# A change to a kernel

A Trainium2 kernel in Tile. Each change is traced through the code before it is run; then its result is given, and at the end why.

## The inputs

From the reference program:

~~~python
D_MODEL = 1024
BATCH = 1
SEQ = 2048
DEPTH = 2
GRID_W = 64
CTX_LEN = 256
EPS = 1e-6
N_DIR = 2
CONV_K = 3
SSD_HEADS = 6
SSD_HEAD_DIM = 64
SSD_GROUPS = 2
SSD_HPG = SSD_HEADS // SSD_GROUPS
SSD_STATE = 64
SSD_CHUNK = 128
SSD_WIDTH = SSD_HEADS * SSD_HEAD_DIM
GDN_HEADS = 4
GDN_HEAD_DIM = 64
GDN_CHUNK = 64
GDN_WIDTH = GDN_HEADS * GDN_HEAD_DIM
ATTN_Q_HEADS = 6
ATTN_KV_HEADS = 2
ATTN_GROUP = ATTN_Q_HEADS // ATTN_KV_HEADS
ATTN_HEAD_DIM = 64
ATTN_WIDTH = ATTN_Q_HEADS * ATTN_HEAD_DIM
ATTN_KV_WIDTH = ATTN_KV_HEADS * ATTN_HEAD_DIM
ATTN_BLOCK = 128
ROPE_THETA = 10000.0
D_MIX = SSD_WIDTH + GDN_WIDTH + ATTN_WIDTH
CONV_SPLITS = (SSD_WIDTH, SSD_GROUPS * SSD_STATE, SSD_GROUPS * SSD_STATE, GDN_WIDTH, GDN_WIDTH, GDN_WIDTH)
CONV_DIM = sum(CONV_SPLITS)
PROJ_SPLITS = (CONV_DIM, SSD_WIDTH, N_DIR * SSD_HEADS, GDN_WIDTH, N_DIR * GDN_HEADS, N_DIR * GDN_HEADS,
               ATTN_WIDTH, ATTN_KV_WIDTH, ATTN_KV_WIDTH, ATTN_WIDTH)
def setup_inputs(seed: int = 0) -> dict:
    key = jax.random.key(seed)
    ks = jax.random.split(key, 24)
    f32 = jnp.float32
    def nrm(k, shape, s):
        return jax.random.normal(k, shape, f32) * s
    def dt_bias_init(k, shape):
        dt = jnp.exp(jax.random.uniform(k, shape, f32, math.log(1e-3), math.log(1e-1)))
        return dt + jnp.log(-jnp.expm1(-dt))
    return {
        'x': nrm(ks[0], (BATCH, SEQ, D_MODEL), 1.0),
        'c': nrm(ks[1], (BATCH, D_MODEL), 1.0),
        'ctx': nrm(ks[2], (BATCH, CTX_LEN, D_MODEL), 1.0),
        'c_ctx': nrm(ks[3], (D_MODEL,), 1.0),
        'norm_w': 1.0 + nrm(ks[4], (DEPTH, D_MODEL), 0.02),
        'w_mod': nrm(ks[5], (DEPTH, D_MODEL, 3 * D_MODEL), D_MODEL ** -0.5),
        'b_mod': nrm(ks[6], (DEPTH, 3 * D_MODEL), 0.01),
        'w_in': nrm(ks[7], (DEPTH, D_MODEL, PROJ_DIM), D_MODEL ** -0.5),
        'conv_w': nrm(ks[8], (DEPTH, CONV_K, CONV_DIM), CONV_K ** -0.5),
        'conv_b': nrm(ks[9], (DEPTH, CONV_DIM), 0.01),
        'ssd_A_log': jnp.log(jax.random.uniform(ks[10], (DEPTH, N_DIR, SSD_HEADS), f32, 1.0, 16.0)),
        'ssd_dt_bias': dt_bias_init(ks[11], (DEPTH, N_DIR, SSD_HEADS)),
        'ssd_D': 1.0 + nrm(ks[12], (DEPTH, SSD_HEADS), 0.1),
        'ssd_norm_w': 1.0 + nrm(ks[13], (DEPTH, SSD_WIDTH), 0.02),
        'gdn_A_log': jnp.log(jax.random.uniform(ks[14], (DEPTH, N_DIR, GDN_HEADS), f32, 1.0, 16.0)),
        'gdn_dt_bias': dt_bias_init(ks[15], (DEPTH, N_DIR, GDN_HEADS)),
        'gdn_norm_w': 1.0 + nrm(ks[16], (DEPTH, GDN_HEAD_DIM), 0.02),
        'q_norm_w': 1.0 + nrm(ks[17], (DEPTH, ATTN_HEAD_DIM), 0.02),
        'k_norm_w': 1.0 + nrm(ks[18], (DEPTH, ATTN_HEAD_DIM), 0.02),
        'w_out': nrm(ks[19], (DEPTH, D_MIX, D_MODEL), D_MIX ** -0.5),
    }
def setup_inputs(seed=0):
    import zlib
    import numpy as np
    out = dict(_drawn_inputs(seed))
    spreads = {}
    factors = {'ctx': 3.143,
     'norm_w': 3.513,
     'b_mod': 3.564,
     'conv_b': 8.0,
     'ssd_D': 22.448,
     'ssd_norm_w': 14.906,
     'gdn_norm_w': 8.0,
     'q_norm_w': 8.0,
     'k_norm_w': 8.0}
    for name, (base, spread) in spreads.items():
        noise = np.random.default_rng([zlib.crc32(name.encode()), seed]).standard_normal(out[name].shape)
        drawn = base * np.exp(spread * noise) if base else spread * noise
        out[name] = jnp.asarray(drawn.astype(out[name].dtype))
    for name, factor in factors.items():
        out[name] = (out[name] * factor).astype(out[name].dtype)
    return out
~~~

## The kernel

This version passes the check below. Parts that the changes do not touch are left out, as marked.

~~~python
from contextlib import ExitStack
import numpy as np
import concourse.bass as bass
import concourse.tile as tile
from concourse import mybir
from concourse._compat import with_exitstack
F32 = mybir.dt.float32
F32R = mybir.dt.float32r
AF = mybir.ActivationFunctionType
ALU = mybir.AluOpType
AX = mybir.AxisListType
PSUM = bass.MemoryType.PSUM
DRAM = bass.MemoryType.DRAM
P = 128
D = 1024
KD = D // P
LC, LX = 256, 2048
NTOK = LC + LX
NT = NTOK // P
TC = LC // P
DEPTH = 2
EPS = 1e-6
# ... lines 23 to 30 left out
GT = 768
def rev(t):
    return TC - 1 - t if t < TC else NT + TC - 1 - t
def _consts():
    k = np.arange(P)
    kk, ii = k[:, None], k[None, :]
    same = (kk // 64) == (ii // 64)
    loc = np.arange(64)[None, :]
    kl = kk % 64
    parts = dict(
        ident=np.eye(P),
        suf=kk > ii, sub=kk < ii, lef=kk <= ii, geb=kk >= ii,
        guf=(kk > ii) & same, gub=(kk < ii) & same, glef=(kk <= ii) & same, ggeb=(kk >= ii) & same,
        cle=kl <= loc, cge=kl >= loc, clt=kl < loc, cgt=kl > loc,
        ones=np.ones((P, P)),
        par=(kk // 64) == np.arange(2)[None, :],
        two=(kk % 2) == np.arange(2)[None, :],
# ... lines 48 to 54 left out
    return off, np.concatenate(arrs, axis=1)
# ... lines 56 to 68 left out
def hybrid_kernel(ctx, tc, x, c, ctx_in, c_ctx, norm_w, w_mod, b_mod, w_in, conv_w, conv_b, ssd_A_log,
# ... lines 70 to 73 left out
    lay = ctx.enter_context(tc.tile_pool(reuse_waits="tile", name="lay", bufs=2))
    dram = ctx.enter_context(tc.tile_pool(name="dram", bufs=1, space=DRAM))
# ... lines 76 to 79 left out
    def cc(n):
        o, w = C_OFF[n]
        return cst[:, o:o + w]
    ident = cc("ident")
# ... lines 84 to 87 left out
    def rsqrt(out_ap, in_ap, n):
        nc.gpsimd.tensor_tensor(out=out_ap, in0=in_ap, in1=mhalf[:, :n], op=ALU.pow)
    sch = const.tile([P, KD, 4], F32R, name="sch")
    with tc.tile_pool(reuse_waits="tile", name="ini", bufs=1) as ini:
# ... lines 92 to 100 left out
    zn_d = dram.tile([NT, P, 640], F32, name="zn_d")
    zt_d = dram.tile([384, NTOK], F32, name="zt_d")
    qt_d = dram.tile([P, HQ, NTOK], F32, name="qt_d")
    pre_d = dram.tile([NT, P, 4, 4, 64], F32, name="pre_d")
# ... lines 105 to 110 left out
    o_d = dram.tile([NT, P, 256], F32, name="o_d")
# ... lines 112 to 114 left out
    mx_d = dram.tile([D, NTOK], F32, name="mx_d")
# ... lines 116 to 126 left out
    def layer_tiles():
        lv = lay.tile([P, 80], F32, name="lv")
# ... lines 129 to 132 left out
    def layer_vectors(l, L, ps=None):
        lv = L[0]
        with ExitStack() as vx:
# ... lines 136 to 147 left out
            pt = ps("ptv")
# ... lines 149 to 152 left out
    def layer_rows(l, L):
        lv, mod, rowv, qkw = L
# ... lines 155 to 161 left out
    def modulation(l, L, ps=None, parts=(0, 1), hook=None, wmp=None):
        lv, mod, rowv, qkw = L
# ... lines 164 to 166 left out
        with ExitStack() as vx:
# ... lines 168 to 172 left out
            for nb in (0, 2, 1, 3, 4, 5):
# ... lines 174 to 196 left out
                if nb < 4:
                    pt = ps("pmt")[:, 0:8]
                    for j in range(4):
                        nc.tensor.matmul(pt[:, 2 * j:2 * j + 2], mr[:, j * P:(j + 1) * P], two, start=True, stop=True)
                    mt = mod[nb % 2][:, 4 * (nb // 2):4 * (nb // 2) + 4, :]
# ... lines 202 to 206 left out
                else:
                    pt = ps("pmt")[0:2, :]
# ... lines 209 to 214 left out
    for l in range(DEPTH):
        last = l == DEPTH - 1
        if l == 0:
            L = layer_tiles()
            def first():
# ... lines 220 to 224 left out
        lv, mod, rowv, qkw = L
# ... lines 226 to 231 left out
        with ExitStack() as ax:
            xp = ax.enter_context(tc.tile_pool(reuse_waits="tile", name="xp", bufs=2))
            npool = ax.enter_context(tc.tile_pool(reuse_waits="tile", name="np", bufs=2))
# ... lines 235 to 237 left out
            cp = ax.enter_context(tc.tile_pool(reuse_waits="tile", name="cp", bufs=2))
            ptr = ax.enter_context(tc.tile_pool(reuse_waits="tile", name="ptr", bufs=3, space=PSUM))
# ... lines 240 to 248 left out
            def qk_tile(t, ps, h0, nh):
                W = nh * 64
                sq = npool.tile([P, 5, 64], F32, name="qsq", tag="qsq", bufs=1)
                nc.scalar.activation(out=sq[:, :nh, :].rearrange("p h d -> p (h d)"), in_=ps[:, :W], func=AF.Square)
                ss = npool.tile([P, 2, 5], F32, name="qss")
# ... lines 254 to 287 left out
                for a, b in ((0, 3), (3, 5)):
                    pt = ptr.tile([P, 4, P], F32R, name="ptq", tag="pt")
# ... lines 290 to 301 left out
            def prep(t0, tb):
                j = 1 if t0 + tb < TC else 0
                xs = []
                for u in range(2):
                    t = t0 + tb + u
                    xt = xp.tile([P, D], F32, name="xt", bufs=2)
                    nc.sync.dma_start(xt, src_tile(l, t))
                    sq = xp.tile([P, D], F32, name="sq", bufs=1)
                    ss = xp.tile([P, 2], F32, name="ss", bufs=4)
# ... lines 311 to 317 left out
                for k2 in range(KD // 2):
                    pt = ptr.tile([P, 2, 256], F32, name="pt")
# ... lines 320 to 346 left out
            for g, (t0, ntl) in enumerate(GRP):
                for bi, (kind, c0, w, arg) in enumerate(blocks):
# ... lines 349 to 394 left out
                    else:
                        for m in range(w // P):
                            ch = c0 // P + m
# ... lines 398 to 430 left out
                            if kind == "t":
                                nc.gpsimd.tensor_copy(halo[:, ch, :], raw[:, 768:770])
                                n0 = GT if g < 2 else GT + 1
# ... lines 434 to 448 left out
                                else:
                                    b0 = t0 * P - 1
                                    nc.sync.dma_start(cv_d[r0, b0:b0 + n0], th[:, :n0])
        with ExitStack() as bx:
# ... lines 453 to 459 left out
            def banks(nx, n):
                psx.close()
                psg[:] = [nx and psx.enter_context(tc.tile_pool(reuse_waits="tile", name="ps_x", bufs=nx, space=PSUM)),
                          psx.enter_context(tc.tile_pool(reuse_waits="tile", name="ps_g", bufs=n, space=PSUM)), 0]
            def slot(name):
                return psg[1].tile([P, 512], F32, name=name, tag="g")
# ... lines 466 to 499 left out
            def unit_main(h, q0, qn, k0t, k1t, st, sp=()):
# ... lines 501 to 503 left out
                pend = []
                def pv():
# ... lines 506 to 511 left out
                for kt in range(k0t, k1t):
                    ks = slice(kt * P, (kt + 1) * P)
                    pt = aslot("pst")
# ... lines 515 to 568 left out
            def attention():
# ... lines 570 to 572 left out
                mb = [unit_max(*un, st) for un, st in zip(big, sb)]
# ... lines 574 to 619 left out
            gp = gpx.enter_context(tc.tile_pool(reuse_waits="tile", name="gp", bufs=1))
            gqx = ExitStack()
            gq = gqx.enter_context(tc.tile_pool(reuse_waits="tile", name="gq", bufs=1))
            ot0 = TC if last else 0
# ... lines 624 to 631 left out
            kdc = gp.tile([P, NT, 2, 4], F32, name="kdc")
            dsc = gp.tile([P, NT, 2, 4], F32, name="dsc")
            def gating():
                with tc.tile_pool(reuse_waits="tile", name="gw", bufs=1) as gw:
                    xg = gw.tile([P, NT, 20], F32, name="xg")
                    nc.vector.tensor_tensor(out=xg, in0=gates[:, :, 0:20], in1=rowv[:, None, 0:20].to_broadcast([P, NT, 20]), op=ALU.add)
                    e = gw.tile([P, NT, 20], F32, name="e")
                    nc.scalar.activation(out=e, in_=xg, func=AF.Abs)
                    nc.scalar.activation(out=e, in_=e, func=AF.Exp, scale=-1.0)
                    u = gw.tile([P, NT, 20], F32, name="u")
                    nc.vector.tensor_scalar(out=u, in0=e, scalar1=2.0, scalar2=None, op0=ALU.add)
# ... lines 643 to 646 left out
                    w = gw.tile([P, NT * 20], F32, name="w")
                    nc.vector.tensor_tensor(out=w, in0=uf, in1=uf, op=ALU.mult)
                    p_ = gw.tile([P, NT * 20], F32, name="p_")
                    nc.vector.tensor_scalar(out=p_, in0=w, scalar1=1.0 / 17.0, scalar2=None, op0=ALU.mult)
                    for q in (15, 13, 11, 9, 7, 5, 3):
                        nc.vector.scalar_tensor_tensor(out=p_, in0=p_, scalar=1.0 / q, in1=w, op0=ALU.add, op1=ALU.mult)
                    nc.vector.scalar_tensor_tensor(out=p_, in0=p_, scalar=1.0, in1=uf, op0=ALU.add, op1=ALU.mult)
                    nc.vector.tensor_scalar(out=xf, in0=xf, scalar1=0.0, scalar2=None, op0=ALU.max)
                    nc.vector.scalar_tensor_tensor(out=sp.rearrange("p a b -> p (a b)"), in0=p_, scalar=2.0, in1=xf,
                                                   op0=ALU.mult, op1=ALU.add)
                    na = gw.tile([P, 20], F32, name="na")
                    nc.scalar.activation(out=na, in_=rowv[:, 20:40], func=AF.Exp)
                    nc.vector.tensor_scalar(out=na, in0=na, scalar1=-1.0, scalar2=None, op0=ALU.mult)
                    nc.vector.tensor_tensor(out=al, in0=sp, in1=na[:, None, :].to_broadcast([P, NT, 20]), op=ALU.mult)
                    nc.scalar.copy(out=alh, in_=al)
                    nc.vector.tensor_tensor(out=all_, in0=al, in1=alh.bitcast(F32), op=ALU.subtract)
                    nc.scalar.activation(out=be, in_=gates[:, :, 20:28], func=AF.Tanh, scale=0.5)
                    nc.vector.tensor_scalar(out=be, in0=be, scalar1=0.5, scalar2=0.5, op0=ALU.mult, op1=ALU.add)
                    def sums(mask, o, n):
                        pa = slot("pa")
                        nc.tensor.matmul(pa[:, 0:NT * n], mask, al[:, :, o:o + n], start=True, stop=True)
                        return pa[:, 0:NT * n].rearrange("p (t h) -> p t h", h=n)
                    eg = gw.tile([P, NT, 8], F32, name="eg")
                    for d, (m, m2) in enumerate((("glef", "guf"), ("ggeb", "gub"))):
                        ds_ = slice(4 * d, 4 * d + 4)
# ... lines 672 to 678 stand in the diff
                            if dst is eg_d:
                                nc.vector.tensor_copy(bi_.rearrange("p (h t) -> p h t", h=4), src[:, :, 4 * d:4 * d + 4].rearrange("p t h -> p h t"))
                            else:
                                nc.vector.tensor_copy(bi_.rearrange("p (t h) -> p t h", h=4), src[:, :, 4 * d:4 * d + 4])
                            pb = slot("pb")
                            nc.tensor.transpose(pb[0:72, 0:P], bi_, ident)
                            bt = gw.tile([72, P], F32, name="bt", bufs=2)
                            nc.vector.tensor_copy(bt, pb[0:72, 0:P])
                            if dst is eg_d:
                                nc.sync.dma_start(dst[d].rearrange("h t n -> (h t) n"), bt)
                            else:
                                for b in range(4):
                                    nc.sync.dma_start(dst[d, :, b % 2, b // 2], bt[:, 32 * b:32 * b + 32])
                    for ch in range(2):
# ... lines 693 to 699 stand in the diff
                        pv = sums(cc("ones"), o, 6)
                        for g in range(2):
                            hs = slice(g * 64, g * 64 + 64)
                            nc.scalar.activation(out=etg[hs, :, d, :], in_=pv[hs, :, 3 * g:3 * g + 3], func=AF.Exp)
                    nc.vector.tensor_tensor(out=dtd, in0=dtd, in1=sp[:, :, 0:12], op=ALU.mult)
            def ssd_states(S):
                with tc.tile_pool(reuse_waits="tile", name="sw1", bufs=2) as sw:
                    nc.gpsimd.memset(S[:, 0, :, :], 0.0)
                    for t in range(NT):
                        xb = sw.tile([P, 4, P], F32, name="xb")
                        nc.sync.dma_start(xb, cv_d[0:512, t * P:(t + 1) * P].rearrange("(m p) n -> p m n", p=P))
                        pt = slot("pt")
                        for m in range(4):
                            nc.tensor.transpose(pt[:, m * P:(m + 1) * P], xb[:, m, :], ident)
                        xn = sw.tile([P, 6, 64], F32, name="xn")
                        nc.scalar.copy(out=xn.rearrange("p h d -> p (h d)"), in_=pt[:, 0:384])
                        bn = sw.tile([P, P], F32, name="bn")
                        nc.vector.tensor_copy(bn, pt[:, 384:512])
                        if t >= ot0:
# ... lines 719 to 721 left out
                        nc.vector.tensor_tensor(out=xd[:, 1], in0=xn, in1=dtd[:, rev(t), 6:12, None].to_broadcast([P, 6, 64]), op=ALU.mult)
                        pst = slot("pst")
# ... lines 724 to 727 left out
                        if t < NT - 1:
                            nc.scalar.copy(out=S[:, t + 1, 0, :], in_=pst[:, 0:192])
                        if rev(t) < NT - 1:
                            nc.vector.tensor_copy(S[:, rev(t) + 1, 1, :], pst[:, 192:384])
                    for p in range(NT - 1):
                        tm = sw.tile([P, 6, 64], F32, name="tm", bufs=1)
                        nc.vector.tensor_tensor(out=tm, in0=S[:, p].rearrange("p a (h d) -> p (a h) d", d=64),
                                                in1=etg[:, p].rearrange("p a h -> p (a h)")[:, :, None].to_broadcast([P, 6, 64]), op=ALU.mult)
                        sv = S[:, p + 1].rearrange("p a n -> p (a n)")
                        nc.vector.tensor_tensor(out=sv, in0=sv, in1=tm.rearrange("p h d -> p (h d)"), op=ALU.add)
            def ssd_out(S):
                with tc.tile_pool(reuse_waits="tile", name="sw2", bufs=2) as sw:
                    def front(t):
                        tr = rev(t)
# ... lines 742 to 745 left out
                        zz = sw.tile([P, 384], F32, name="zz")
                        nc.sync.dma_start(zz, zn_d[t, :, 0:384])
                        m1 = sw.tile([P, 6, P], F32, name="m1")
                        nc.gpsimd.tensor_tensor(out=m1, in0=cc("geb")[:, None, :].to_broadcast([P, 6, P]),
# ... lines 750 to 758 left out
                        for g in range(2):
                            hs = slice(g * 64, g * 64 + 64)
# ... lines 761 to 787 left out
                    def middle(t, xn, zz, wq, yf, y2):
# ... lines 789 to 791 left out
                        nc.vector.tensor_tensor(out=yf, in0=py[:, 0:384], in1=yf, op=ALU.add)
                        nc.gpsimd.tensor_tensor(out=yf, in0=yf, in1=zz, op=ALU.mult)
                        sq = sw.tile([P, 2], F32, name="sq")
                        nc.scalar.activation(out=y2, in_=yf, func=AF.Square, accum_out=sq[:, 0:1])
                        nc.vector.tensor_scalar(out=sq[:, 0:1], in0=sq[:, 0:1], scalar1=1.0 / 384, scalar2=4 * EPS, op0=ALU.mult, op1=ALU.add)
                        rsqrt(sq[:, 1:2], sq[:, 0:1], 1)
                        nc.vector.tensor_scalar(out=yf, in0=yf, scalar1=sq[:, 1:2], scalar2=None, op0=ALU.mult)
                        return t, yf
                    def back(t, yf):
                        pt = slot("pt")
                        mt = sw.tile([P, 3, P], F32, name="mt", bufs=1)
                        for m in range(3):
                            nc.tensor.transpose(pt[:, m * P:(m + 1) * P], yf[:, m * P:(m + 1) * P], ident)
                        for m in range(3):
                            nc.scalar.activation(out=mt[:, m, :], in_=pt[:, m * P:(m + 1) * P], func=AF.Copy, scale=lv[:, 76 + m:77 + m])
                        nc.sync.dma_start(mx_d[0:384, t * P:(t + 1) * P].rearrange("(m p) n -> p m n", p=P), mt)
                    cur = front(ot0)
                    for t in range(ot0, NT):
                        mid = middle(*cur)
                        if t + 1 < NT:
                            cur = front(t + 1)
# ... lines 813 to 815 left out
            def bcm(n):
                return cc(n)[:, None, :].to_broadcast([P, 4, 64])
            def gdn_pre(rq, tiles, gw):
                def front(t):
                    tr = rev(t)
                    tsl = slice(t * P, (t + 1) * P)
                    wo_ = t >= ot0
                    kq = gw.tile([P, 2, 2, P], F32, name="kq")
                    kv_ = gw.tile([P, 4, P], F32, name="kv_")
                    nc.sync.dma_start(kv_, cv_d[896:1408, tsl].rearrange("(m p) n -> p m n", p=P))
                    if wo_:
                        nc.sync.dma_start(kq[:, 1], cv_d[640:896, tsl].rearrange("(m p) n -> p m n", p=P))
                    nq = 4 if wo_ else 0
                    pt = slot("ptg")
                    if wo_:
                        for m in range(2):
                            nc.tensor.transpose(pt[:, m * P:(m + 1) * P], kq[:, 1, m, :], ident)
                    for m in range(2):
                        nc.tensor.transpose(pt[:, 256 + m * P:384 + m * P], kv_[:, m, :], ident)
                    sq = gw.tile([P, 8, 64], F32, name="sqg")
                    c0 = 256 - nq * 64
                    nc.scalar.activation(out=sq[:, 4 - nq:8, :].rearrange("p h d -> p (h d)"), in_=pt[:, c0:512], func=AF.Square)
                    ss = gw.tile([P, 2, 8], F32, name="ssg")
                    nc.vector.tensor_reduce(ss[:, 0, 4 - nq:8], sq[:, 4 - nq:8, :], axis=AX.X, op=ALU.add)
# ... lines 840 to 846 stand in the diff
                    rg = gw.tile([P, 2, 2, 4, 64], F32R, name="rg")
                    for i, (m_, r_, c_) in enumerate((("cle", t, 12), ("cge", tr, 16))):
                        for a, av in enumerate((alh, all_)):
                            nc.gpsimd.tensor_tensor(out=rg[:, i, a], in0=bcm(m_), in1=bch(av[:, r_, c_:c_ + 4].bitcast(F32)), op=ALU.mult)
                    pd = slot("pdg")
                    for i, m_ in enumerate(("guf", "gub")):
                        for a in range(2):
                            nc.tensor.matmul(pd[:, 0:256], maskr[m_], rg[:, i, a].rearrange("p h n -> p (h n)"), start=(i + a == 0), stop=(i + a == 2))
                    ee = gw.tile([P, 4, 64], F32, name="eeg")
                    nc.scalar.activation(out=ee.rearrange("p h n -> p (h n)"), in_=pd[:, 0:256], func=AF.Exp)
                    return t, kq, kv_, pre, ee
                def back(t, kq, kv_, pre, ee):
                    tsl = slice(t * P, (t + 1) * P)
                    wo_ = t >= ot0
                    pv = slot("ptv")
                    for m in range(2):
                        nc.tensor.transpose(pv[:, m * P:(m + 1) * P], kv_[:, 2 + m, :], ident)
                        nc.tensor.transpose(pv[:, 256 + m * P:384 + m * P], pre[:, 3, 2 * m:2 * m + 2, :].rearrange("p h d -> p (h d)"), ident)
                    nc.scalar.copy(out=pre[:, 2].rearrange("p h d -> p (h d)"), in_=pv[:, 0:256])
                    nc.scalar.copy(out=kq[:, 0].rearrange("p m n -> p (m n)"), in_=pv[:, 256:512])
                    nk = 2 if wo_ else 1
                    nc.sync.dma_start(kt_d[0:nk * 256, tsl].rearrange("(m p) n -> p m n", p=P), kq[:, 0:nk].rearrange("p k m n -> p (k m) n"))
                    for a in range(2):
                        pg = slot("pg")
                        hs = slice(a * 64, a * 64 + 64)
                        for ch in range(2):
                            cs = slice(ch * 64, ch * 64 + 64)
                            for m in range(2):
                                nk = 2 if wo_ else 1
                                nc.tensor.matmul(pg[cs, m * P:m * P + nk * 64], kq[hs, 0, m, cs], kq[hs, 0:nk, m, cs],
# ... lines 877 to 883 left out
                    k0 = 0 if wo_ else 1
                    nc.sync.dma_start(pre_d[t, :, k0:4], pre[:, k0:4])
# ... lines 886 to 889 left out
                cur = front(tiles[0])
                for i, t in enumerate(tiles):
                    prv = cur
                    if i + 1 < len(tiles):
                        cur = front(tiles[i + 1])
                    back(*prv)
            def gdn_solve(t0, ntl):
                np_ = ntl * 16
                with tc.tile_pool(reuse_waits="tile", name="gs", bufs=1, side="right") as gs:
                    N = gs.tile([P, 32, 32], F32, name="N")
                    B = gs.tile([P, 2, 32], F32, name="B")
                    X = gs.tile([P, 2, 32, 32], F32, name="X")
                    tm = gs.tile([P, 2, 256], F32, name="tmg")
                    nc.sync.dma_start(N[:np_].rearrange("p j i -> p (j i)"), cd_d[t0:t0 + ntl].rearrange("t a c h j i -> (t a c h) (j i)"))
                    for d in range(2):
                        nc.sync.dma_start(X[:, d].rearrange("p a b -> p (a b)"), eye_in)
# ... lines 906 to 908 left out
                    nc.vector.tensor_tensor(out=N[:np_], in0=N[:np_], in1=B[:np_, 0, :, None].to_broadcast([np_, 32, 32]), op=ALU.mult)
                    for m in range(31, 0, -1):
                        n = 32 - m
                        tv = tm[:np_, 0, 0:m * n].rearrange("p (a b) -> p a b", b=n)
                        nc.vector.tensor_tensor(out=tv, in0=N[:np_, 0:m, m:m + 1].to_broadcast([np_, m, n]),
                                                in1=X[:np_, 0, m:m + 1, m:32].to_broadcast([np_, m, n]), op=ALU.mult)
                        nc.vector.tensor_tensor(out=X[:np_, 0, 0:m, m:32], in0=X[:np_, 0, 0:m, m:32], in1=tv, op=ALU.subtract)
                    for m in range(31):
                        n, r = m + 1, 31 - m
                        tv = tm[:np_, 1, 0:r * n].rearrange("p (a b) -> p a b", b=n)
                        nc.gpsimd.tensor_tensor(out=tv, in0=M[:np_, m + 1:32, m:m + 1].to_broadcast([np_, r, n]),
                                            in1=X[:np_, 1, m:m + 1, 0:n].to_broadcast([np_, r, n]), op=ALU.mult)
                        nc.gpsimd.tensor_tensor(out=X[:np_, 1, m + 1:32, 0:n], in0=X[:np_, 1, m + 1:32, 0:n], in1=tv, op=ALU.subtract)
                    for d, T in enumerate((N, M)):
                        nc.vector.tensor_tensor(out=X[:np_, d], in0=X[:np_, d], in1=B[:np_, d:d + 1, :].to_broadcast([np_, 32, 32]), op=ALU.mult)
# ... lines 924 to 929 stand in the diff
                b0 = (slice(64, 96), slice(32, 64))
# ... lines 931 to 947 stand in the diff
                        xu = xf[u % 2]
                        xt = gw.tile([P, 2, 4, 32], F32, name="xt_")
                        kq = gw.tile([P, 2, 4, P], F32, name="kqc")
                        er = gw.tile([P, 4, P], F32, name="er")
                        acv = gw.tile([P, 2, 4, 4, 64], F32, name="acv")
                        k0 = 0 if want_o else 1
# ... lines 954 to 961 stand in the diff
                            nc.sync.dma_start(xt[b0[d]].rearrange("p c h i -> p (c h) i"), xd_d[d, 1, td, d].rearrange("c h j i -> j (c h) i"))
# ... lines 963 to 1094 stand in the diff
                    gdn_solve(t0, ntl)
            with tc.tile_pool(reuse_waits="tile", name="sr", bufs=1) as sr:
                S = sr.tile([P, NT, 2, 192], F32, name="S")
                ssd_states(S)
                ssd_out(S)
            gqx.close()
            att = attention()
            for _ in range(8):
                next(att)
            banks(0, 4)
            gdn_chain(rq)
            for _ in att:
                pass
            gpx.close()
            splx.close()
# ... lines 1110 to 1114 left out
            def load_mix(t):
                ts = slice(t * P, (t + 1) * P)
                parts = []
                for c, (k0, k1) in enumerate(((0, 5), (5, 8))):
                    pl_ = (dp0, dp)[c]
                    mt = pl_.tile([P, k1 - k0, P], F32, name=f"mt{c}", bufs=1)
                    nc.sync.dma_start(mt, mx_d[k0 * P:k1 * P, ts].rearrange("(k p) n -> p k n", p=P))
                    if c == 1:
# ... lines 1123 to 1130 left out
                        nc.vector.scalar_tensor_tensor(out=mt, in0=mt, scalar=0.5, in1=zs, op0=ALU.mult, op1=ALU.mult)
                    mh = pl_.tile([P, k1 - k0, P], F32R, name=f"mh{c}")
                    nc.scalar.copy(out=mh, in_=mt)
                    ml = pl_.tile([P, k1 - k0, P], F32R, name=f"ml{c}")
                    nc.vector.tensor_tensor(out=ml, in0=mt, in1=mh.bitcast(F32), op=ALU.subtract)
                    parts += [(mh[:, k], ml[:, k]) for k in range(k1 - k0)]
                return parts
            def project(ps, mix, n):
                for k, (mh, ml) in enumerate(mix):
                    for i, (a, w) in enumerate(((mh, woh), (mh, wol), (ml, woh))):
                        nc.tensor.matmul(ps, a, w[k][:, n * 512:n * 512 + 512],
                                         start=(k == 0 and i == 0), stop=(k == KD - 1 and i == 2))
            def finish(t, pss):
                if t in (ot0, TC):
                    gate[:] = [dp0.tile([P, D], F32, name="gate", bufs=1)]
                    nc.sync.dma_start(gate[0], gt_d[l, int(t < TC):int(t < TC) + 1, :].to_broadcast([P, D]))
                xt = dpool[0].tile([P, D], F32, name="xtd", tag="ws")
# ... lines 1148 to 1157 left out
            pend, ahead = [], next_layer()
# ... lines 1159 to 1181 left out
        if not last:
            L = Ln[0]
# ... lines 1184 to 1206 left out
~~~

## The check

Each version is built for the chip and then run in the instruction-level simulator with its race detector on. The run must end, and the outputs must be finite and agree with the reference within bounds. A version can fail by a data race, a semaphore race, a deadlock, NaN or inf, wrong values, a read of memory that it has not written, or a refusal by the build. The simulator fills memory that was never written with NaN and refuses most reads of bytes that still belong to an earlier tile. Tile gives a tile its slot at its first write; tiles of one tag take their slots in the order in which the code first writes them, while other ready work may be reordered; a deadlock over slots is found when the kernel is built.

## Change 1, to the kernel above

~~~diff
--- before.py
+++ after.py
@@ -672,7 +672,7 @@
                         nc.scalar.activation(out=eg[:, :, ds_], in_=sums(cc(m), 12 + 4 * d, 4), func=AF.Exp)
                         pk = sums(cc(m2), 12 + 4 * d, 4)
                         for c in range(2):
-                            nc.scalar.activation(out=kdc[(1 - d) * 64:(2 - d) * 64, :, c, :], in_=pk[c * 64:c * 64 + 64], func=AF.Exp)
+                            nc.scalar.activation(out=kdc[(1 - d) * 64:(2 - d) * 64, :, 1 - c if d else c, :], in_=pk[c * 64:c * 64 + 64], func=AF.Exp)
                     for src, dst in ((be, be_d), (eg, eg_d)):
                         for d in range(2):
                             bi_ = gw.tile([P, 72], F32, name="bi_", bufs=2)
@@ -693,7 +693,7 @@
                         pv = sums(cc("par")[:, ch:ch + 1].to_broadcast([P, P]), 12, 8)
                         for d in range(2):
                             hs = slice(d * 64, d * 64 + 64)
-                            nc.scalar.activation(out=dsc[hs, :, ch, :], in_=pv[hs, :, 4 * d:4 * d + 4], func=AF.Exp)
+                            nc.scalar.activation(out=dsc[hs, :, 1 - ch if d else ch, :], in_=pv[hs, :, 4 * d:4 * d + 4], func=AF.Exp)
                     for d, (m, m2, o) in enumerate((("lef", "suf", 0), ("geb", "sub", 6))):
                         nc.scalar.activation(out=ecum[:, :, o:o + 6], in_=sums(cc(m), o, 6), func=AF.Exp)
                         nc.scalar.activation(out=dtd[:, :, o:o + 6], in_=sums(cc(m2), o, 6), func=AF.Exp)
@@ -840,7 +840,8 @@
                     nc.vector.tensor_scalar(out=ss[:, 0, 4 - nq:8], in0=ss[:, 0, 4 - nq:8], scalar1=EPS, scalar2=None, op0=ALU.add)
                     rsqrt(ss[:, 1, 4 - nq:8], ss[:, 0, 4 - nq:8], 4 + nq)
                     if wo_:
-                        nc.vector.tensor_scalar(out=rq[:, t, :], in0=ss[:, 1, 0:4], scalar1=0.125, scalar2=None, op0=ALU.mult)
+                        nc.vector.tensor_scalar(out=rq[:, 0, t, :], in0=ss[:, 1, 0:4], scalar1=0.125, scalar2=None, op0=ALU.mult)
+                        nc.gpsimd.tensor_copy(rq[:, 1, rev(t), :], rq[:, 0, t, :])
                     pre = gw.tile([P, 4, 4, 64], F32, name="pre")
                     nc.vector.tensor_tensor(out=pre[:, 3], in0=pt[:, 256:512].rearrange("p (h d) -> p h d", d=64),
                                             in1=ss[:, 1, 4:8, None].to_broadcast([P, 4, 64]), op=ALU.mult)
@@ -924,6 +925,9 @@
                         nc.vector.tensor_copy(T[:np_], X[:np_, d].rearrange("p a b -> p b a"))
                         for k, src in enumerate((X[:np_, d], T[:np_])):
                             nc.sync.dma_start(xd_d[d, k, t0:t0 + ntl].rearrange("t a c h j i -> (t a c h) (j i)"), src.rearrange("p j i -> p (j i)"))
+            def behind(mm, prev):
+                tc.add_manual_dep(mm.ins, prev.ins.name, mybir.DependencyInfo(
+                    mybir.DependencyClass.NoSync, mybir.DependencyReason.DATA), reason="order")
             def gdn_chain(rq):
                 dk = (slice(0, 64), slice(64, 128))
                 tk = (slice(64, 128), slice(0, 64))
@@ -931,17 +935,27 @@
                 b1 = (slice(96, 128), slice(0, 32))
                 c0 = (slice(0, 32), slice(32, 64))
                 c1 = (slice(32, 64), slice(0, 32))
-                cS = (slice(0, 64), slice(64, 128))
-                cO = (slice(64, 128), slice(0, 64))
                 with ExitStack() as gx:
                     gr = gx.enter_context(tc.tile_pool(reuse_waits="tile", name="gr2", bufs=1))
                     gw = gx.enter_context(tc.tile_pool(reuse_waits="tile", name="gw2", bufs=2))
                     xf = [gr.tile([P, 2, 4, 64], F32, name=f"xf{i}") for i in range(2)]
                     for i in range(2):
                         nc.gpsimd.memset(xf[i], 0.0)
-                    Z = [gw.tile([P, 4, 64], F32, name=f"Z{d}") for d in range(2)]
+                    S = gw.tile([P, 4, 64], F32, name="Sc")
+                    nc.gpsimd.memset(S, 0.0)
+                    msk = gr.tile([P, 64], F32, name="msk")
+                    rqr = gr.tile([P, NT, 2, 4], F32, name="rqr")
                     for d in range(2):
-                        nc.gpsimd.memset(Z[d], 0.0)
+                        nc.gpsimd.tensor_copy(msk[tk[d]], cc(("cle", "cge")[d])[tk[d]])
+                        for i in range(2):
+                            c = 1 - i if d else i
+                            nc.gpsimd.tensor_copy(rqr[tk[d], :, i, :], rq[c * 64:c * 64 + 64, d])
+                    def by_chunk(d, dram2, tile3, store=False):
+                        v = dram2.rearrange("(c p) x -> p c x", c=2)
+                        for i in ((slice(0, 2),) if d == 0 else (0, 1)):
+                            j = i if d == 0 else 1 - i
+                            a, b_ = tile3[tk[d], i], v[:, j]
+                            nc.sync.dma_start(b_, a) if store else nc.sync.dma_start(a, b_)
                     def prep(u):
                         tl = (u, rev(u))
                         want_o = u >= ot0
@@ -954,8 +968,7 @@
                         for d in range(2):
                             td = tl[d]
                             tsl = slice(td * P, (td + 1) * P)
-                            pw = pre_d[td].rearrange("(c p) k h n -> p c k (h n)", c=2)
-                            nc.sync.dma_start(acv[tk[d], :, k0:4].rearrange("p c k h n -> p c (k h n)"), pw[:, :, k0:4].rearrange("p c k x -> p c (k x)"))
+                            by_chunk(d, pre_d[td, :, k0:4].rearrange("p k h n -> p (k h n)"), acv[:, :, k0:4].rearrange("p c k h n -> p c (k h n)"))
                             for a, bb, cx in ((d, b0, c0), (1 - d, b1, c1)):
                                 nc.sync.dma_start(xu[bb[d], :, :, cx[d]].rearrange("p c h i -> p (c h) i"),
                                                   xd_d[d, 0, td, a].rearrange("c h j i -> j (c h) i"))
@@ -963,132 +976,124 @@
                             nk = 2 if want_o else 1
                             nc.sync.dma_start(kq[dk[d], 0:nk].rearrange("p k h n -> p (k h) n"), kt_d[0:nk * 256, tsl].rearrange("(h p) n -> p h n", p=64))
                             nc.sync.dma_start(er[dk[d]], eg_d[d:d + 1, :, u].to_broadcast([64, 4, P]))
-                        wb = gw.tile([P, 2, 2, 4, P], F32, name="wb")
                         nc.vector.tensor_tensor(out=kq[:, 0], in0=kq[:, 0], in1=er, op=ALU.mult)
-                        for d in range(2):
-                            nc.gpsimd.tensor_tensor(out=wb[dk[d], d, :, :, cS[d]].rearrange("p c h n -> p (c h) n"),
-                                                    in0=cc("ident")[dk[d], None, dk[d]].to_broadcast([64, 8, 64]),
-                                                    in1=dsc[dk[d], u].rearrange("p c h -> p (c h)")[:, :, None].to_broadcast([64, 8, 64]), op=ALU.mult)
-                            nc.gpsimd.tensor_tensor(out=wb[tk[d], d, :, :, cS[d]], in0=acv[tk[d], :, 3],
-                                                    in1=kdc[tk[d], u, :, :, None].to_broadcast([64, 2, 4, 64]), op=ALU.mult)
-                            if want_o:
-                                nc.gpsimd.tensor_tensor(out=wb[dk[d], d, :, :, cO[d]], in0=kq[dk[d], 1].rearrange("p h (c n) -> p c h n", c=2),
-                                                        in1=er[dk[d]].rearrange("p h (c n) -> p c h n", c=2), op=ALU.mult)
-                                nc.vector.tensor_tensor(out=wb[tk[d], d, :, :, cO[d]], in0=acv[tk[d], :, 0],
-                                                        in1=cc("cle" if d == 0 else "cge")[tk[d], None, None, :].to_broadcast([64, 2, 4, 64]), op=ALU.mult)
+                        kdw = gw.tile([P, 2, 4, 64], F32, name="kdw")
+                        nc.gpsimd.tensor_tensor(out=kdw, in0=acv[:, :, 3], in1=kdc[:, u, :, :, None].to_broadcast([P, 2, 4, 64]), op=ALU.mult)
+                        if want_o:
+                            nc.gpsimd.tensor_tensor(out=kq[:, 1], in0=kq[:, 1], in1=er, op=ALU.mult)
+                            nc.vector.tensor_tensor(out=acv[:, :, 0], in0=acv[:, :, 0], in1=msk[:, None, None, :].to_broadcast([P, 2, 4, 64]), op=ALU.mult)
                         pv = slot("pv")
                         pvv = pv[:, 0:256].rearrange("p (c h n) -> p c h n", c=2, h=4)
-                        for d in range(2):
-                            for c in range(2):
-                                for h in range(4):
-                                    nc.tensor.matmul(pvv[b1[d], c, h, :], acv[b0[d], c, 1, h, c1[d]], xt[b0[d], c, h, :],
+                        for c in range(2):
+                            for h in range(4):
+                                for d in range(2):
+                                    nc.tensor.matmul(pvv[b1[d], c, h, :], acv[b0[d], 1 - c if d else c, 1, h, c1[d]], xt[b0[d], c, h, :],
                                                      start=True, stop=True, tile_position=(b0[d].start, b1[d].start))
                         vt = gw.tile([P, 2, 4, 32], F32, name="vt")
                         for d in range(2):
                             nc.scalar.activation(out=vt[b1[d]], in_=pvv[b1[d]], func=AF.Copy, scale=-1.0)
                         pzv = pv[:, 256:512].rearrange("p (c h n) -> p c h n", c=2, h=4)
-                        for d in range(2):
-                            for c in range(2):
-                                for h in range(4):
+                        for c in range(2):
+                            for h in range(4):
+                                for d in range(2):
                                     nc.tensor.matmul(pzv[b0[d], c, h, :], vt[b1[d], c, h, :], xu[b1[d], c, h, c1[d]],
                                                      start=True, stop=True, tile_position=(b1[d].start, b0[d].start))
                         for d in range(2):
                             nc.scalar.copy(out=xu[b0[d], :, :, c1[d]], in_=pzv[b0[d]])
-                        return xu, kq, acv, wb
-                    def step(u, Z, xu, kq, acv, wb):
+                        return xu, kq, acv, kdw
+                    def step(u, S, xu, kq, acv, kdw):
                         tl = (u, rev(u))
                         want_o = u >= ot0
                         second = (u >= 1) if u < TC else (u >= TC + (NT - TC) // 2)
-                        ox = None
+                        ox = op_ = None
                         if want_o:
-                            ox = [gw.tile([P, 4, 64], F32, name=f"ox{d}") for d in range(2)]
-                            op_ = None
+                            ox = gw.tile([P, 2, 4, 64], F32, name="ox")
                             if second:
                                 op_ = gw.tile([P, 2, 256], F32, name="op_", bufs=1)
                                 for d in range(2):
-                                    nc.sync.dma_start(op_[:, d], o_d[tl[d]])
+                                    by_chunk(d, o_d[tl[d]], op_)
                         for s in range(2):
-                            cd = (s, 1 - s)
-                            cp = (nc.scalar.copy, nc.vector.tensor_copy)
-                            pp = [None, None]
-                            pb_ = slot("p")
-                            for d in range(2):
-                                pp[d] = pb_[:, 256 * d:256 * d + 256].rearrange("p (h n) -> p h n", n=64)
-                                for h in range(4):
-                                    nc.tensor.matmul(pp[d][tk[d], h, :], kq[dk[d], 0, h, cd[d] * 64:cd[d] * 64 + 64], Z[d][dk[d], h, :],
-                                                     start=True, stop=True)
-                            r = [None, None]
-                            for d in range(2):
-                                r[d] = gw.tile([P, 4, 64], F32, name=f"r{d}")
-                                nc.vector.tensor_tensor(out=r[d][tk[d]], in0=acv[tk[d], cd[d], 2], in1=pp[d][tk[d]], op=ALU.subtract)
-                            pb_ = slot("p")
-                            for d in range(2):
-                                pp[d] = pb_[:, 256 * d:256 * d + 256].rearrange("p (h n) -> p h n", n=64)
-                                for h in range(4):
-                                    nc.tensor.matmul(pp[d][tk[d], h, :], xu[tk[d], cd[d], h, :], r[d][tk[d], h, :], start=True, stop=True)
-                            for d in range(2):
-                                cp[d](out=Z[d][tk[d]], in_=pp[d][tk[d]])
-                            Zn = [None, None]
-                            pb_ = slot("p")
-                            for d in range(2):
-                                pp[d] = pb_[:, 256 * d:256 * d + 256].rearrange("p (h n) -> p h n", n=64)
-                                Zn[d] = gw.tile([P, 4, 64], F32, name=f"Z{d}")
-                                m = slice(0, P) if want_o else cS[d]
-                                for h in range(4):
-                                    nc.tensor.matmul(pp[d][m, h, :], wb[:, d, cd[d], h, m], Z[d][:, h, :], start=True, stop=True)
-                            for d in range(2):
-                                cp[d](out=Zn[d][dk[d]], in_=pp[d][dk[d]])
-                                if want_o:
-                                    hc = slice(cd[d] * 64, cd[d] * 64 + 64)
-                                    cp[d](out=ox[d][hc], in_=pp[d][tk[d]])
-                            Z = Zn
+                            cs = [slice(c * 64, c * 64 + 64) for c in (s, 1 - s)]
+                            pab = slot("p")
+                            pa = pab[:, 0:256].rearrange("p (h n) -> p h n", n=64)
+                            pb = pab[:, 256:512].rearrange("p (h n) -> p h n", n=64)
+                            for h in range(4):
+                                for d in range(2):
+                                    nc.tensor.matmul(pa[tk[d], h, :], kq[dk[d], 0, h, cs[d]], S[dk[d], h, :], start=True, stop=True)
+                            sd = gw.tile([P, 4, 64], F32, name="sd")
+                            nc.gpsimd.tensor_tensor(out=sd, in0=S, in1=dsc[:, u, s, :, None].to_broadcast([P, 4, 64]), op=ALU.mult)
+                            r = gw.tile([P, 4, 64], F32, name="r")
+                            nc.vector.tensor_tensor(out=r, in0=acv[:, s, 2], in1=pa, op=ALU.subtract)
+                            po_ = want_o and slot("p")[:, 0:256].rearrange("p (h n) -> p h n", n=64)
+                            first = [None, None]
+                            for h in range(4):
+                                for d in range(2):
+                                    mb = nc.tensor.matmul(pb[tk[d], h, :], xu[tk[d], (s, 1 - s)[d], h, :], r[tk[d], h, :], start=True, stop=True)
+                                for d in range(2 if want_o else 0):
+                                    mm = nc.tensor.matmul(po_[tk[d], h, :], kq[dk[d], 1, h, cs[d]], S[dk[d], h, :], start=(h == 0), stop=False)
+                                    behind(mm, mb)
+                                    if h:
+                                        behind(mm, first[d])
+                                    else:
+                                        first[d] = mm
+                            V = gw.tile([P, 4, 64], F32, name="Vc")
+                            nc.scalar.copy(out=V, in_=pb)
+                            pc = slot("p")[:, 0:256].rearrange("p (h n) -> p h n", n=64)
+                            for h in range(4):
+                                for d in range(2):
+                                    nc.tensor.matmul(pc[dk[d], h, :], kdw[tk[d], s, h, :], V[tk[d], h, :], start=True, stop=True)
+                                for d in range(2 if want_o else 0):
+                                    nc.tensor.matmul(po_[tk[d], h, :], acv[tk[d], s, 0, h, :], V[tk[d], h, :], start=False, stop=(h == 3))
+                            Sn = gw.tile([P, 4, 64], F32, name="Sc")
+                            nc.vector.tensor_tensor(out=Sn, in0=sd, in1=pc, op=ALU.add)
+                            if want_o:
+                                nc.scalar.copy(out=ox[:, s], in_=po_)
+                            S = Sn
                         if want_o and not second:
                             for d in range(2):
-                                nc.sync.dma_start(o_d[tl[d]], ox[d].rearrange("p h n -> p (h n)"))
+                                by_chunk(d, o_d[tl[d]], ox.rearrange("p c h n -> p c (h n)"), store=True)
                             ox = None
-                        return Z, ox and (ox, op_)
+                        return S, None if ox is None else (ox, op_)
+                    def out(u, ox, op_):
+                        tl = (u, rev(u))
+                        zz = gw.tile([P, 2, 4, 64], F32, name="zzg")
+                        for d, t in enumerate(tl):
+                            by_chunk(d, zn_d[t, :, 384:640], zz.rearrange("p c h n -> p c (h n)"))
+                        ss = gw.tile([P, 2, 8], F32, name="sso")
+                        sq = gw.tile([P, 8, 64], F32, name="sqo")
+                        rf = rqr[:, u].rearrange("p a b -> p (a b)")
+                        nc.gpsimd.tensor_tensor(out=ox.rearrange("p c h n -> p c (h n)"), in0=op_, in1=ox.rearrange("p c h n -> p c (h n)"), op=ALU.add)
+                        nc.scalar.activation(out=sq, in_=ox.rearrange("p c h n -> p (c h) n"), func=AF.Square)
+                        nc.vector.tensor_reduce(ss[:, 0], sq, axis=AX.X, op=ALU.add)
+                        nc.vector.tensor_tensor(out=ss[:, 0], in0=ss[:, 0], in1=rf, op=ALU.mult)
+                        nc.vector.tensor_tensor(out=ss[:, 0], in0=ss[:, 0], in1=rf, op=ALU.mult)
+                        nc.vector.tensor_scalar(out=ss[:, 0], in0=ss[:, 0], scalar1=1.0 / 64, scalar2=EPS, op0=ALU.mult, op1=ALU.add)
+                        rsqrt(ss[:, 1], ss[:, 0], 8)
+                        nc.vector.tensor_tensor(out=ss[:, 1], in0=ss[:, 1], in1=rf, op=ALU.mult)
+                        zf = zz.rearrange("p c h n -> p (c h) n")
+                        nc.gpsimd.tensor_tensor(out=zf, in0=zf, in1=ss[:, 1, :, None].to_broadcast([P, 8, 64]), op=ALU.mult)
+                        nc.vector.tensor_tensor(out=ox, in0=ox, in1=zz, op=ALU.mult)
+                        pt = slot("pto")
+                        for c in range(2):
+                            for m in range(2):
+                                nc.tensor.transpose(pt[:, (2 * c + m) * P:(2 * c + m + 1) * P], ox[:, c, 2 * m:2 * m + 2, :].rearrange("p h n -> p (h n)"), ident)
+                        mt = gw.tile([P, 2, 2, P], F32, name="mto")
+                        nc.scalar.activation(out=mt.rearrange("p c m n -> p (c m n)"), in_=pt, func=AF.Copy, scale=lv[:, 79:80])
+                        for d, t in enumerate(tl):
+                            for c in range(2):
+                                n0 = t * P + (1 - c if d else c) * 64
+                                nc.sync.dma_start(mx_d[384:640, n0:n0 + 64].rearrange("(m p) n -> p m n", p=P), mt[:, c, :, tk[d]])
                     pend = None
                     nxt = prep(0)
                     for u in range(NT):
                         cur, nxt = nxt, prep(u + 1) if u + 1 < NT else None
-                        Z, ox = step(u, Z, *cur)
+                        S, ox = step(u, S, *cur)
                         if pend is not None:
-                            gdn_out(*pend, rq, gw)
-                        pend = (u, ox) if ox is not None else None
-                    gdn_out(*pend, rq, gw)
-            def gdn_out(u, oxs, rq, gw):
-                ox, op_ = oxs
-                tl = (u, rev(u))
-                zz = gw.tile([P, 2, 4, 64], F32, name="zzg")
-                ss = gw.tile([P, 2, 2, 4], F32, name="sso")
-                rt = gw.tile([P, 2, 4], F32, name="rto")
-                for d, t in enumerate(tl):
-                    nc.sync.dma_start(zz[:, d], zn_d[t, :, 384:640].rearrange("p (h d) -> p h d", d=64))
-                    nc.gpsimd.tensor_tensor(out=ox[d], in0=op_[:, d].rearrange("p (h n) -> p h n", n=64), in1=ox[d], op=ALU.add)
-                    nc.gpsimd.tensor_copy(rt[:, d], rq[:, t, :])
-                    sq = gw.tile([P, 4, 64], F32, name="sqo")
-                    nc.scalar.activation(out=sq, in_=ox[d], func=AF.Square)
-                    nc.vector.tensor_reduce(ss[:, 0, d, :], sq, axis=AX.X, op=ALU.add)
-                rf = rt.rearrange("p a b -> p (a b)")
-                s0 = ss[:, 0].rearrange("p a b -> p (a b)")
-                s1 = ss[:, 1].rearrange("p a b -> p (a b)")
-                nc.vector.tensor_tensor(out=s0, in0=s0, in1=rf, op=ALU.mult)
-                nc.vector.tensor_tensor(out=s0, in0=s0, in1=rf, op=ALU.mult)
-                nc.vector.tensor_scalar(out=s0, in0=s0, scalar1=1.0 / 64, scalar2=EPS, op0=ALU.mult, op1=ALU.add)
-                rsqrt(s1, s0, 8)
-                nc.vector.tensor_tensor(out=s1, in0=s1, in1=rf, op=ALU.mult)
-                pt = slot("pto")
-                for d in range(2):
-                    nc.gpsimd.tensor_tensor(out=zz[:, d], in0=zz[:, d], in1=ss[:, 1, d, :, None].to_broadcast([P, 4, 64]), op=ALU.mult)
-                    nc.vector.tensor_tensor(out=ox[d], in0=ox[d], in1=zz[:, d], op=ALU.mult)
-                    for m in range(2):
-                        nc.tensor.transpose(pt[:, (2 * d + m) * P:(2 * d + m + 1) * P], ox[d][:, 2 * m:2 * m + 2, :].rearrange("p h n -> p (h n)"), ident)
-                mt = gw.tile([P, 4, P], F32, name="mto")
-                nc.scalar.activation(out=mt.rearrange("p m n -> p (m n)"), in_=pt, func=AF.Copy, scale=lv[:, 79:80])
-                for d, t in enumerate(tl):
-                    nc.sync.dma_start(mx_d[384:640, t * P:(t + 1) * P].rearrange("(m p) n -> p m n", p=P), mt[:, 2 * d:2 * d + 2])
+                            out(*pend)
+                        pend = (u, *ox) if ox is not None else None
+                    out(*pend)
             gating()
-            rq = gp.tile([P, NT, 4], F32, name="rq")
+            rq = gp.tile([P, 2, NT, 4], F32, name="rq")
             with tc.tile_pool(reuse_waits="tile", name="gw1", bufs=2, side="right") as gw:
                 for t0, ntl in ((0, 2), (2, 8), (10, 8)):
                     gdn_pre(rq, range(t0, t0 + ntl), gw)
~~~

### Trace

1. The hunks in order.
- `kdc`: for d=1 the chunk index becomes `1 - c`.
- `dsc`: the same flip, `1 - ch`.
- `rq` gains a direction axis; GpSimd copies `rq[:, 0, t, :]` to `rq[:, 1, rev(t), :]`.
- New helper `behind`: a NoSync edge.
- `cS`, `cO`, `Z0/Z1` go; `S` (tag `Sc`, pool `gw2`, bufs 2), `msk`, `rqr`, `by_chunk` come.
- `acv` is loaded through `by_chunk`.
- `wb` gives way to `kdw` and in-place products; `prep` matmuls run d innermost; `step` uses banks `pab`, `po_`, `pc` of tag `g` (`banks(0, 4)`); `out` replaces `gdn_out`; `rq` is `[P, 2, NT, 4]`.

2. Chunk order. At step s direction 0 needs chunk s and direction 1 chunk 1-s. `by_chunk` for d=1 pairs tile index i with DRAM chunk `j = 1 - i`, so `acv[:, s]` holds chunk s on 64:128 and chunk 1-s on 0:64. `kdc` for d=1 writes partitions `(1-1)*64:64` = `tk[1]` at index `1 - c`; `dsc` writes `hs` = `dk[1]` at `1 - ch`. Both agree with `acv`. `xt`, `xu` and `kq` keep chunk order: `xu[tk[d], (s, 1 - s)[d]]` and `cs[d]` convert, and `prep` reads `acv[b0[d], 1 - c if d else c]` beside `xt[b0[d], c]`, chunk c on both sides.

3. `rq` and `rqr`. `rev` is its own inverse: rev(0)=1, rev(2)=17, rev(9)=10. `rq[:, 1, u]` therefore holds tile rev(u) = `tl[1]`. Is anything unwritten read? In layer 0 `ot0 = 0` and all 18 columns are written. In the last layer `ot0 = 2`, `wo_` is false for t=0,1, so columns 0 and 1 of both halves are never written, yet `nc.gpsimd.tensor_copy(rqr[tk[d], :, i, :], rq[c * 64:c * 64 + 64, d])` reads all NT columns. That is a read of NaN fill or of an earlier tile's bytes, certain if layer 1's `gdn_chain` is reached. The values would not reach an output, since `out` uses `rqr[:, u]` only for u≥10 there.

4. The same copy moves partitions: d=0, i=0 reads 0:64 and writes 64:128. The Trainium skill's "GPSIMD Engine Reference" says core k works on its own 16 partitions for ordinary compute; whether the builder accepts this copy is not shown, so it stays open.

5. Slots. Per s the tag `g` tiles are `pab`, `po_`, `pc`: three of four banks. `pab` is freed after the `V` copy, `pc` after `Sn`, `po_` after `ox[:, s]`; none of these needs a later slot. `Sc`: `Sn` takes the second slot while `S` is read by `pa`, `sd` and `po_`; the next `Sn` takes the slot of the old `S`, whose readers need nothing from it. `ox` of trip u lives until `out(u)`, issued after `step(u+1)`: two live, bufs 2. `op_` has `bufs=1`: the load for u+1 waits for the add in `out(u)`, whose inputs are complete after `step(u)`, and no compute in `step(u+1)` reads `op_`. No cycle forms through data.

6. `po_` flags. `start=(h == 0)` once per d; d=0 writes partitions 64:128 and d=1 0:64, different quadrants, so neither clears the other's bits. h=1..3 overwrite cleared columns, kept behind `first[d]`; the second group with `start=False` adds at set columns. The arithmetic is q·S + A·V as before.

7. Row tiles in `po_`. The first group for d=0 is `matmul(po_[tk[0], h, :], kq[dk[0], 1, ...], S[dk[0]...])`: operands start at partition 0, row tile 0, output 64:128, columns h·64 to h·64+64. The second is `matmul(po_[tk[0], h, :], acv[tk[0], s, 0, ...], V[tk[0]...])`: row tile 64, same bank, quadrants and columns. The Trainium skill's "PSUM — Partial Sum Buffer" states that two TensorE writes from different row tiles of one tiling mode into one bank × quadrant collide unless software synchronizes them. Tile gives two TensorE instructions queue order only. What semaphore path joins them? The second group waits for `V`, which waits for the eight `pb` matmuls. Issue order at h=3 is pb(3,0), pb(3,1), then po(3,0), po(3,1), held there by `behind(mm, mb)`. Completion of pb(3,1) covers po(h≤2) by matmul program order, but po(3,·) is issued after it. Nothing waits on po(3,·). So po(3,0) from row tile 0 and the `acv` matmuls from row tile 64 write one bank and quadrant pair with no semaphore between them, and at h=3 the same bytes. `behind` is `NoSync`, so it adds no wait. In layer 0 `want_o` holds at u=0, so this arises at u=0, s=0.

8. Row tiles in `pab`. `pa` (rows `dk[d]`) and `pb` (rows `tk[d]`) share the bank and output `tk[d]`. `pb` reads `r`, which `nc.vector.tensor_tensor(out=r, ..., in1=pa)` writes after all of `pa`; that chain orders them. Within `pa`, `pb` or `pc`, the two d use rows 0 and 64 but write opposite halves.

9. `prep` with d innermost. `pvv`: d=0 rows 64:96 to partitions 96:128, d=1 rows 32:64 to 0:32, distinct quadrants of one bank. `pzv`: outputs 64:96 and 32:64, behind the `vt` copies. Each quadrant of `pv` has one row tile writing it.

10. Whole-partition operands. `r`, `sd`, `kdw`, `Sn` now span 128 partitions. `pa` and `pb` are filled by `tk[0]`∪`tk[1]`, `pc` by `dk[0]`∪`dk[1]`, `acv[:, :, k0:4]` by both `by_chunk` calls, `S` by the memset. `acv[:, :, 0]` and `kq[:, 1]` are touched only under `want_o`. `r` and `Sn` take one PSUM input each; the GpSimd products read SBUF only. The diagonal matmul by `dsc` is replaced by `sd`, same product; the `wb` waits are replaced by those on `kdw`, `kq` and `acv`.

11. `o_d` and `out`. At u=2 d=0 stores tile 2 and d=1 tile 17; at u=17 d=0 loads tile 17 and d=1 tile 2. Store and load both map to natural row order, so the partner direction is added. `pt` block `2c+m` has columns = partitions of `ox`; `mt[:, c, :, tk[d]]` goes to `n0` with chunk `1 - c` for d=1, matching the layout. `rf` is (chunk index, head), eight values as in `ss`.

12. Weighing. Step 4 is an open builder matter with no printed line deciding it. Step 3 is certain but comes only in layer 1. Step 7 is structural, independent of timing, and is met on the first trip of layer 0's chain, ahead of step 3. The forecast is a PSUM conflict on `po_` between the last `kq`·`S` matmuls and the `acv`·`V` matmuls, with the unwritten `rq` read next in line.

Verdict before the run: it fails with a data race (chance of passing: 14 in 100).

### Result

The version failed with a data race.

~~~text
PsumBankConflict: PSUM bank conflict (core 0): PE WRITE(p_12923) and the earlier PE WRITE(p_12923) both use PSUM bank 5, partitions 64-95, and nothing orders them: the earlier instruction is PE instruction #5882 and engine PE is only synchronized with PE instructions through #5881. PSUM collision: two Tensor Engine matmuls from different row tiles (stationary operands at SBUF partitions 0 and 64, tiling mode 64x64) write the same PSUM bank quadrant (partitions 64-127 and 64-127) without ordering. The PE array runs different row tiles of one tiling mode concurrently; on trn2 this is NRT error 1004 (PSUM_COLLISION) at 4 or more fp32 columns per matmul and silently wrong sums at 1-2 columns.
Prior Instruction I-12938 :  PE Matmult out=[dt.float32@p_12923_set+32960:[[512, 64], [1, 64]]] in=[dt.float32@Sc_12779_set+192:[[256, 64], [1, 64]], dt.float32@kqc_12790_set+896:[[1024, 64], [1, 64]]] start_tensor_calc=False stop_tensor_calc=False tile_size=(64, 64) tile_position=(0, 64) 
Current Instruction I-12945 :  PE Matmult out=[dt.float32@p_12923_set+32768:[[512, 64], [1, 64]]] in=[dt.float32@Vc_12940_set+16384:[[256, 64], [1, 64]], dt.float32@acv_12792_set+131072:[[2048, 64], [1, 64]]] start_tensor_calc=False stop_tensor_calc=False tile_size=(64, 64) tile_position=(64, 64) 
~~~

## Trying a fix

Step 7 found this. PE instruction #5882, I-12938, is `po_` h=3, d=0 from row tile 0; I-12945 is the `acv`·`V` matmul of h=0, d=0 from row tile 64. Synchronization ends at #5881, the last `pb` matmul. Each `po_` matmul must precede a `pb` matmul that `V` waits for.

~~~diff
--- before.py
+++ after.py
@@ -950,5 +950,5 @@
                         for i in range(2):
                             c = 1 - i if d else i
-                            nc.gpsimd.tensor_copy(rqr[tk[d], :, i, :], rq[c * 64:c * 64 + 64, d])
+                            nc.gpsimd.tensor_copy(rqr[tk[d], ot0:, i, :], rq[c * 64:c * 64 + 64, d, ot0:])
                     def by_chunk(d, dram2, tile3, store=False):
                         v = dram2.rearrange("(c p) x -> p c x", c=2)
@@ -1028,13 +1028,16 @@
                             first = [None, None]
                             for h in range(4):
-                                for d in range(2):
-                                    mb = nc.tensor.matmul(pb[tk[d], h, :], xu[tk[d], (s, 1 - s)[d], h, :], r[tk[d], h, :], start=True, stop=True)
+                                mms = []
                                 for d in range(2 if want_o else 0):
                                     mm = nc.tensor.matmul(po_[tk[d], h, :], kq[dk[d], 1, h, cs[d]], S[dk[d], h, :], start=(h == 0), stop=False)
-                                    behind(mm, mb)
                                     if h:
                                         behind(mm, first[d])
                                     else:
                                         first[d] = mm
+                                    mms.append(mm)
+                                for d in range(2):
+                                    mb = nc.tensor.matmul(pb[tk[d], h, :], xu[tk[d], (s, 1 - s)[d], h, :], r[tk[d], h, :], start=True, stop=True)
+                                    for mm in mms:
+                                        behind(mb, mm)
                             V = gw.tile([P, 4, 64], F32, name="Vc")
                             nc.scalar.copy(out=V, in_=pb)
~~~

Both `po_` matmuls of each h now precede both `pb` matmuls of that h, so the wait of `V` covers all eight before `acv` starts. First writes keep the order `pab`, `po_`, `pc`, and no older tile needs the current `pb` to be freed, so no slot cycle is expected. The hidden fault of step 3 is closed by copying only columns from `ot0`. Left-out lines and scheduling under the reversed edges remain the risk. Chance of passing: 80 in 100.

The patched version passed the check.

The run confirms that moving `po_` ahead of `pb` for each h, with edges in that direction, closes the reported conflict; it was not run on a chip. This cures the fault and keeps both `po_` groups. It gives up issuing a `pb` matmul ahead of its h's `po_` matmuls. "Must precede" is too strong: any wait that covers the first group, such as one on its own last matmuls, would also order the writes. The `rqr` hunk was not tested alone.

## Why change 1 failed

The rule is in the message and in the Trainium skill's "PSUM — Partial Sum Buffer": matmuls from different row tiles of one tiling mode must not write one bank × quadrant unsynchronized. Before the change, `wb[:, d, cd[d], h, m]` and `Z[d][:, h, :]` spanned all 128 partitions, so one matmul formed both products and no second row tile wrote that output. On a chip an overlap at 64 columns gives error 1004; whether the two overlap in time, with the `V` copy between them, is not run.

The trace in hindsight. Step 7 decided it, with the right cause. Its "Nothing waits on po(3,·)" is false as worded: `nc.scalar.copy(out=ox[:, s], in_=po_)` waits on it, after the second group. "Covers po(h≤2)" assumed that the scheduler keeps code order: `behind(mm, mb)` put each `po_` after a `pb`, and no edge put a later `pb` after a `po_`. The patched version has such edges.

Step 3's second fault, reading unwritten `rq` columns 0 and 1, is not what the message reports, and no run shown here tests it alone. The patched version lacks it, since it copies `ot0:` only.

Step 4's doubt is settled for builder and simulator: the patched version keeps the cross-partition copy. Step 5 did not count `pv`, `pto` or the left-out attention slots; the build found no deadlock.

To carry over. When matmuls from different row tiles of one tiling mode write one PSUM bank and quadrant, at the same columns or at others, check that a semaphore wait before the second group lands on the last matmul of the first group or on one issued after it, or that an explicit drain stands between the groups. A `NoSync` edge fixes queue order only and can push a matmul past that wait.
